# A change to a kernel

A Trainium2 kernel in raw Bass. Each change is traced through the code before it is run; then its result is given, and at the end why.

## The inputs

From the reference program:

~~~python
D_MODEL = 2048
BATCH = 1
SEQ = 256
DEPTH = 1
HEAD_DIM = 64
NSA_WIDTH = D_MODEL // 2
NSA_HEADS = NSA_WIDTH // HEAD_DIM
NSA_KV_HEADS = NSA_HEADS // 4
NSA_KV_WIDTH = NSA_KV_HEADS * HEAD_DIM
CMP_BLOCK = 32
CMP_STRIDE = 16
CMP_HIDDEN = 4 * HEAD_DIM
SEL_BLOCK = 64
SEL_TOPK = 16
WINDOW = 512
Q_BLOCK = 128
SEL_FORCE = 1.0e4
MLSTM_WIDTH = D_MODEL // 4
MLSTM_HEADS = 4
MLSTM_HEAD_DIM = MLSTM_WIDTH // MLSTM_HEADS
MLSTM_CHUNK = 64
MLSTM_CONV = 4
CONV_CHANNELS = D_MODEL // 4
CONV_WIDTH = 31
MIX_WIDTH = NSA_WIDTH + MLSTM_WIDTH + CONV_CHANNELS
IN_SPLITS = (NSA_WIDTH, NSA_KV_WIDTH, NSA_KV_WIDTH, NSA_KV_WIDTH, NSA_KV_WIDTH, NSA_KV_WIDTH, NSA_KV_WIDTH, 3 * NSA_HEADS, MLSTM_WIDTH, MLSTM_WIDTH, MLSTM_WIDTH, MLSTM_WIDTH, MLSTM_HEADS, MLSTM_HEADS, 2 * CONV_CHANNELS)
IN_WIDTH = sum(IN_SPLITS)
N_GROUPS = 4
EXPERTS_PER_GROUP = 8
N_EXPERTS = N_GROUPS * EXPERTS_PER_GROUP
EXPERT_HIDDEN = D_MODEL // 4
TOP_K_INNER = 2
MOE_BLOCK = 128
NORM_EPS = 1e-6
~~~

The reference program's inputs, by name, type and shape:

~~~text
x: float32 [1, 256, 2048]
attn_norm_g: float32 [1, 2048]
w_in: float32 [1, 2048, 5688]
cmp_pos_k: float32 [1, 32, 64]
cmp_w1_k: float32 [1, 2048, 256]
cmp_w2_k: float32 [1, 256, 64]
cmp_pos_v: float32 [1, 32, 64]
cmp_w1_v: float32 [1, 2048, 256]
cmp_w2_v: float32 [1, 256, 64]
nsa_out_g: float32 [1, 1024]
mlstm_conv_w: float32 [1, 4, 1024]
mlstm_conv_b: float32 [1, 1024]
mlstm_i_bias: float32 [1, 4]
mlstm_f_bias: float32 [1, 4]
mlstm_out_g: float32 [1, 512]
conv_w: float32 [1, 31, 512]
conv_b: float32 [1, 512]
conv_ln_g: float32 [1, 512]
conv_ln_b: float32 [1, 512]
w_out: float32 [1, 2048, 2048]
ffn_norm_g: float32 [1, 2048]
router_w_group: float32 [1, 2048, 4]
router_b_group: float32 [1, 4]
router_w_expert: float32 [1, 2048, 32]
router_b_expert: float32 [1, 4, 8]
expert_w_gate: float32 [1, 32, 2048, 512]
expert_w_up: float32 [1, 32, 2048, 512]
expert_w_down: float32 [1, 32, 512, 2048]
final_norm_g: float32 [2048]
~~~

## The kernel

This version passes the check below. Parts that the changes do not touch are left out, as marked.

~~~python
from contextlib import ExitStack
import concourse.bass as bass
import numpy as np
from concourse import mybir
F32 = mybir.dt.float32
I32 = mybir.dt.int32
ALU = mybir.AluOpType
ACT = mybir.ActivationFunctionType
AX = mybir.AxisListType.X
P = 128
T = 256
TT = T // P
D = 2048
DK = D // P
DH = 64
HEADS, GROUPS, HPG = 16, 4, 4
# ... lines 17 to 20 left out
EPS, LN_EPS = 1e-6, 1e-5
NEG = -1.0e30
E, EG, EI = 32, 4, 8
SLOTS = 64
# ... lines 25 to 31 stand in the diff
STEP = [(q, i) for q, quad in enumerate(QUADS) for i in range(len(quad))]
NV = len(STEP)
FIRST = [STEP.index((q, 0)) for q in range(len(QUADS))]
GATHER_LATE = [GROUP_ORDER[q] in ("fixed", "twin") for q in range(len(QUADS))]
# ... lines 36 to 48 stand in the diff
            wide += 1
        else:
            yield small
            small += 1
RANK_AT = list(ranks())
def column_of(s):
    q, i = STEP[s]
    return sum(QUADS[q][:i])
def place_of(s):
    return STEP[s][0] % 2, column_of(s)
def scatters_at(s):
    q, i = STEP[s]
    twin = STEP[TWIN][0]
    if q in (0, twin):
        return []
    if q == twin + 1:
# ... lines 65 to 73 left out
ADDS = [(s, *g) for s in range(NV) for g in scatters_at(s)]
# ... lines 75 to 99 left out
COL = dict(zip(WIDTH, np.cumsum([0] + list(WIDTH.values()))[:-1].tolist()))
# ... lines 101 to 109 left out
        elif part in ("w1k", "w1v"):
# ... lines 111 to 130 left out
OUT_SLOTS = [(1, 2), (3, 4), (0, 5), (1, 2)]
OUT_DMAS = 10
OUT_ORDER = [(0, 1), (1, 1), (0, 0), (1, 0), (2, 1), (2, 0), (3, 1), (3, 0)]
CHUNK_SLOT = [3, 4, 0, 5, 1, 2]
# ... lines 135 to 167 left out
def build(nc, x, attn_norm_g, w_in, cmp_pos_k, cmp_w1_k, cmp_w2_k, cmp_pos_v, cmp_w1_v, cmp_w2_v, nsa_out_g,
# ... lines 169 to 171 left out
    with ExitStack() as ctx:
        def sb(name, shape, dt=F32, stack=ctx):
            return stack.enter_context(nc.sbuf_tensor(name, shape, dt))
        def sem(name):
            return ctx.enter_context(nc.semaphore(name))
        PS = ctx.enter_context(nc.psum_tensor("PS", [P, 8, 512], F32))
# ... lines 178 to 183 left out
        before = sb("before", [P, P])
        small_c = sb("small_c", [P, 8])
        EPS_C, LN_EPS_C, ONE_C, ZERO_C = (small_c[:, i:i + 1] for i in range(4))
# ... lines 187 to 240 left out
        Y2 = sb("Y2", [P, 2, D])
        XG = sb("XG", [P, 2, DK, P])
        xn = sb("xn", [P, TT, DK, P])
        sel = sb("sel", [P, TT, P])
        selw = sb("selw", [P, TT, P])
# ... lines 246 to 252 stand in the diff
        rt = sb("rt", [P, 16, TT])
        rank = sb("rank", [P, TT, E])
        wgt = sb("wgt", [P, TT, E])
        rank_p = sb("rank_p", [P, TT, NV])
# ... lines 257 to 260 left out
        order_i = sb("order_i", [1, NV], I32)
        sort_c = sb("sort_c", [E, 3])
        fold4 = sb("fold4", [P, 64])
# ... lines 264 to 276 stand in the diff
        fold = hTe[:, 0, 0:EG + E]
        past_picks = ro[:, :, :, :].rearrange("p a t n -> p (a t n)")
        last_sw, last_y = past_picks[:, 0:T], past_picks[:, T:T + 512]
# ... lines 280 to 383 left out
        slots_ready = sem("slots_ready")
        wgt_ready = sem("wgt_ready")
        sort_turned = sem("sort_turned")
# ... lines 387 to 394 stand in the diff
        g_saved = sem("g_saved")
        w_used = [sem(f"w_used{c}") for c in range(CHUNKS)]
        h_saved = sem("h_saved")
        h_turned_e = sem("h_turned_e")
        silu_done = sem("silu_done")
        hid_ready = sem("hid_ready")
        y_saved_a = sem("y_saved_a")
        y_saved_d = sem("y_saved_d")
        sw_filled = sem("sw_filled")
        sw_saved = sem("sw_saved")
        sc_filled = sem("sc_filled")
        sc_added = sem("sc_added")
        ov_loaded = [sem(f"ov_loaded{c}") for c in range(CHUNKS)]
# ... lines 408 to 430 left out
        def whole(slot):
            if slot == RESULTS:
                return Y2[:, :, :].rearrange("p a n -> p (a n)")
            return spare[:, :] if slot == SPARE else ring_flat[:, slot, :]
        def weight_rows(slot, j):
            if slot == ASIDE:
                return aside_halves[j // 4][:, 512 * (j % 4):512 * (j % 4) + 512]
            return whole(slot)[:, 512 * j:512 * j + 512]
# ... lines 439 to 453 left out
        for first, _ in OUT_SLOTS:
# ... lines 455 to 457 left out
        def _(sp):
# ... lines 459 to 468 left out
            for n, name in enumerate(SLABS):
# ... lines 470 to 474 left out
                if name == "small":
                    gate = COL["gate"]
                    ig = COL["mi"]
                    sp.dma_start(dst[:, :, 0:48], w_in_v[:, :, gate:gate + 48]).then_inc(small_loaded, 16)
# ... lines 479 to 484 left out
            def load_chunk(e, n, c):
                g = CHUNKS * n + c
                if n and held_by(g) is not None:
                    m, d = divmod(held_by(g), CHUNKS)
                    sp.wait_ge(w_used[d], m + 1)
# ... lines 490 to 492 left out
            for m, pair in enumerate(OUT_SLOTS):
                if m < 3:
                    sp.wait_ge(unit_done, max(last_use[s] for s in pair))
# ... lines 496 to 501 left out
                for half, s in enumerate(pair):
                    cols = slice(512 * m + 256 * half, 512 * m + 256 * half + 256)
                    for p in range(2):
                        for g in range(2):
                            sp.dma_start(ring[64 * g:64 * g + 64, s, 4 * p:4 * p + 4, :],
                                         wo_heads[p, g, :, :, cols]).then_inc(w_loaded[pair[0]], 16)
                    sp.dma_start(ring[:, s, 8:16, :], wo_rest[:, :, cols]).then_inc(w_loaded[pair[0]], 16)
            for c in range(1, CHUNKS - 1):
# ... lines 510 to 514 left out
            load_chunk(E - STATIC, 0, CHUNKS - 1)
            for n in range(1, STATIC):
                for c in range(1, CHUNKS):
                    if SLOT_OF[CHUNKS * n + c] == ASIDE:
# ... lines 519 to 522 left out
            def overflow():
                sp.wait_ge(blocks_ready, 3)
                wanted = sp.value_load(blk_i[0:1, 3 * BLOCKS:3 * BLOCKS + 1], min_val=0, max_val=BLOCKS)
                with sp.If(wanted > 0):
                    with sp.Fori(0, BLOCKS) as b:
                        with sp.If(wanted > b):
                            e = sp.value_load(blk_i[0:1, bass.ds(b, 1)], min_val=0, max_val=E - 1)
                            for c in range(CHUNKS):
                                sp.wait_ge(w_used[c], E - 1)
                            for c in range(CHUNKS):
# ... lines 533 to 535 left out
                            sp.sem_inc(ov_left, 1)
                        with sp.Else():
                            for c in range(CHUNKS):
                                sp.sem_inc(ov_loaded[c], CHUNK_INC)
# ... lines 540 to 547 stand in the diff
            sp.dma_start(fin_g[:, :], final_norm_g.partition_broadcast(P)).then_inc(fing_loaded, 16)
            for t in range(TT):
                for cols in range(2):
                    sp.wait_ge(fin_ready, 2 * t + cols + 1)
# ... lines 552 to 555 left out
        def _(pool):
            done = [0]
            def step(ins):
                done[0] += 1
                ins.then_inc(const_step, 1)
                pool.wait_ge(const_step, done[0])
            def triangle(tile, base, fill, col, row, op=ALU.is_ge):
                step(pool.affine_select(out=tile, in_=tile, compare_op=op, fill=fill, base=base,
                                        pattern=[[col, tile.shape[1]]], channel_multiplier=row))
# ... lines 565 to 576 left out
            for i in range(2):
                step(pool.iota(dist[:, i, :], [[1, P]], base=-P * (1 - i), channel_multiplier=-1,
                               allow_small_or_imprecise_dtypes=True))
            triangle(dist[:, 1, :], 0, NEG, -1, 1)
            for t in range(TT):
                step(pool.iota(dist_c[:, t, :], [[16, 16]], base=31 - P * t, channel_multiplier=-1,
# ... lines 583 to 589 left out
            step(pool.iota(countdown[:, :], [[-1, E]], base=E, channel_multiplier=0,
                           allow_small_or_imprecise_dtypes=True))
            step(pool.iota(slot_id[:, :], [[1, SLOTS]], base=0, channel_multiplier=0,
                           allow_small_or_imprecise_dtypes=True))
            step(pool.iota(row_id[:, :], [[0, 1]], base=0, channel_multiplier=1,
# ... lines 595 to 601 left out
            for r in (0, 64):
                copy = pool.tensor_copy(fold[r:r + EG + E, :], ident[r:r + EG + E, r:r + EG + E])
                if r == 0:
                    step(copy)
# ... lines 606 to 612 stand in the diff
            step(pool.iota(SORT_TIE, [[0, 1]], base=E, channel_multiplier=-1, allow_small_or_imprecise_dtypes=True))
            triangle(SORT_TIE, E - STATIC - 1, -1.0, 0, -1)
            step(pool.iota(SORT_ADD, [[0, 1]], base=STATIC - E, channel_multiplier=1,
# ... lines 616 to 618 left out
            while v < NV:
                n = 1
                while v + n < NV and RANK_AT[v + n] == RANK_AT[v] + n:
                    n += 1
                step(pool.iota(rank_at[:, v:v + n], [[1, n]], base=RANK_AT[v], channel_multiplier=0,
                               allow_small_or_imprecise_dtypes=True))
# ... lines 625 to 635 stand in the diff
        @block.tensor
        def _(pe):
            def keep_warm(bank, times, n=14):
                for _ in range(times):
# ... lines 640 to 881 left out
            def out_part(v, features, first, last):
# ... lines 883 to 885 left out
                for k in features:
                    if k in (0, 4):
                        pe.wait_ge(attn_out, HPG * (STEPS.index((k // 4, t)) + 1))
# ... lines 889 to 892 left out
            def out_halves(features, half):
                for v in (6, 7):
                    m, t = OUT_ORDER[v]
                    slot = OUT_SLOTS[m][half]
# ... lines 897 to 1009 left out
            def gather(q, f):
                n = 8 * q + f
                if f >= 2:
                    pe.wait_ge(g_saved, n - 1)
                for k in (2 * f, 2 * f + 1):
                    for t in range(TT):
                        mm = pe.matmul(PS[:, 6 + f % 2, (k % 2) * P:(k % 2) * P + rows_of_group(q)], xn[:, t, k, :],
                                       sel[:, t, 0:rows_of_group(q)], start=(t == 0), stop=(t == TT - 1))
                mm.then_inc(g_filled, 1)
            def gate_up(c, part=0, column=0, width=SLOTS, slots=None, bank=0):
                gate_slot, up_slot = (CHUNK_SLOT[c // 2 * 2], CHUNK_SLOT[c // 2 * 2 + 1]) if slots is None else slots
                for j in range(4):
                    x_ = XG[:, part, 4 * c + j, column:column + width]
                    gate = pe.matmul(PS[0:width, bank, :], x_, weight_rows(gate_slot, 4 * (c % 2) + j),
                                     start=(c == 0 and j == 0), stop=(c == 3 and j == 3))
                    up = pe.matmul(PS[64:64 + width, bank, :], x_, weight_rows(up_slot, 4 * (c % 2) + j),
                                   start=(c == 0 and j == 0), stop=(c == 3 and j == 3))
                return gate, up
# ... lines 1028 to 1046 left out
            def down(c, width=SLOTS, slot=None):
                slot = CHUNK_SLOT[c] if slot is None else slot
# ... lines 1049 to 1066 left out
            def scatter(n, blocks=(0, 1)):
                at, buf, t, cols = ADDS[n]
                if 0 in blocks:
                    pe.wait_ge(y_saved_a, filled_by(n))
                    pe.wait_ge(y_saved_d, filled_by(n))
# ... lines 1072 to 1075 left out
                for b in blocks:
                    mm = pe.matmul(PS[:, 4 + 2 * cols + b, :], SW[0:rows, buf, t * P:(t + 1) * P],
                                   Y2[0:rows, buf, (2 * cols + b) * 512:(2 * cols + b + 1) * 512], start=True, stop=True)
                if 1 in blocks:
                    mm.then_inc(sc_filled, 1)
            def turn_weights(s):
                q = STEP[s][0]
                n = added_at(s + 1)
                pe.wait_ge(selw_ready, q + 1)
                if added_by(n, 1):
                    pe.wait_ge(sc_added, added_by(n, 1))
                rows = rows_of_group(q)
                for t in range(TT):
                    mm = pe.transpose(PS[0:rows, 6, t * P:(t + 1) * P], selw[:, t, 0:rows], ident[:, :])
                mm.then_inc(sw_filled, 1)
                turns[0] += 1
            def turn_last_weights():
# ... lines 1093 to 1097 left out
                mm.then_inc(sw_filled, 1)
                turns[0] += 1
            def scatter_last():
                pe.wait_ge(y_saved_a, NV)
                pe.wait_ge(y_saved_d, NV)
                pe.wait_ge(sw_saved, len(QUADS) + 1)
                pe.wait_ge(sc_added, NG - 4)
                for t in range(TT):
                    for b in range(4):
                        mm = pe.matmul(PS[:, 4 * (1 - t) + b, :], last_sw[32 * b:32 * b + 32, t * P:(t + 1) * P],
                                       last_y[32 * b:32 * b + 32, :], start=True, stop=True)
# ... lines 1109 to 1115 stand in the diff
                return chunk_here(s, c // 2 * 2), chunk_here(s, c // 2 * 2 + 1)
            def gate_ups(s, c):
                part, column = STEP[s][0] % 2, column_of(s)
                if WIDTH_AT[s] == 32:
                    gate, up = gate_up_small(c, part, column, pair_here(s, c))
                else:
                    gate, up = gate_up(c, part, column, WIDTH_AT[s], pair_here(s, c))
# ... lines 1123 to 1137 stand in the diff
                    scatter(n)
                if not ahead and behind:
                    scatter(behind[0], (0,))
                pe.wait_ge(h_saved, s + 1)
                if s:
                    pe.wait_ge(hid_ready, s)
                hidden_turn(WIDTH_AT[s]).then_inc(h_turned_e, 1)
                if not ahead and behind:
                    scatter(behind[0], (1,))
                elif behind:
                    for n in behind:
                        scatter(n)
            def downs(s):
                pe.wait_ge(hid_ready, s + 1)
                if s:
# ... lines 1153 to 1169 stand in the diff
                if added_by(added_at(FIRST[q]), 1):
                    pe.wait_ge(sc_added, added_by(added_at(FIRST[q]), 1))
            def gather_all(q):
                gather_room(q)
                for f in range(8):
                    gather(q, f)
            def first_gate_ups(q):
                if q:
                    if FIRST[q] == TWIN:
# ... lines 1179 to 1195 stand in the diff
                pe.wait_ge(xn_ready, 4 * TT + 1)
                for f in range(3):
                    gather(0, f)
                for c in range(4):
                    pe.wait_ge(g_saved, 2 * c + 2)
                    gate_ups(0, c)
# ... lines 1202 to 1207 left out
                    for f in range(2 * c + 3, min(2 * c + 5, 8)):
                        gather(0, f)
                    if c == 1:
                        block_starts()
            def gates_of(s):
                if STEP[s][1] == 0:
                    first_gate_ups(STEP[s][0])
                else:
                    for c in range(4):
                        gate_ups(s, c)
            def next_gather(s):
                q, i = STEP[s]
                if i == len(QUADS[q]) - 1 and q + 1 < len(QUADS) and not GATHER_LATE[q]:
                    gather_all(q + 1)
            def overflow():
                wanted = pe.value_load(blk_i[0:1, 3 * BLOCKS:3 * BLOCKS + 1], min_val=0, max_val=BLOCKS)
                with pe.If(wanted > 0):
                    with pe.Fori(0, BLOCKS) as b:
                        with pe.If(wanted > b):
# ... lines 1227 to 1229 left out
                            pe.wait_ge(y_saved_a, NV - 1)
                            pe.wait_ge(y_saved_d, NV - 1)
# ... lines 1232 to 1248 left out
                            for c in range(4):
                                _, up = gate_up(c)
                            up.then_inc(ov_pe, 1)
# ... lines 1252 to 1260 left out
                            for i in range(4):
# ... lines 1262 to 1264 left out
                                for c in range(2):
                                    mm = pe.matmul(PS[:, OV_BANK[i] + c, :], SW[0:SLOTS, OV_BUF, t * P:(t + 1) * P],
                                                   Y2[0:SLOTS, OV_BUF, (2 * cols + c) * 512:(2 * cols + c + 1) * 512],
# ... lines 1268 to 1274 left out
            for s in range(NV):
                if s == STATIC:
                    pe.wait_ge(blocks_ready, 3)
                if s == NV - 1:
                    overflow()
                    for c in range(4):
# ... lines 1281 to 1283 left out
                        gate_ups(s, c)
                        if c < 2:
                            scatter(EARLY + c)
                    pe.wait_ge(h_saved, s + 1)
                    pe.wait_ge(hid_ready, s)
# ... lines 1289 to 1296 stand in the diff
                    pe.wait_ge(slots_ready, 4)
                    hidden_turn(WIDTH_AT[s]).then_inc(h_turned_e, 1)
                    turn_weights(s)
                    keep_warm(3, 1)
                    downs(s)
                    continue
                if s == FIRST[1] - 1:
                    gather_room(1)
                    gather(1, 0)
                    gather(1, 1)
                    turned_hidden(s)
                    gather(1, 2)
                    gather(1, 3)
                    downs(s)
# ... lines 1311 to 1320 stand in the diff
            scatter_last()
        @block.scalar
        def _(act):
# ... lines 1324 to 1327 left out
            with nc.allow_non_contiguous_dma(reason="a norm's weights, one column per feature block"):
                load_rows(attn_gc[:, :], attn_norm_g[0].rearrange("(k p) -> p k", p=P), gain_first)
            act_n = [0]
            def step(ins):
                act_n[0] += 1
                ins.then_inc(act_step, 1)
                act.wait_ge(act_step, act_n[0])
            act.wait_ge(consts_ready, 1)
            step(act.activation(st[:, 2:3], EPS_C, ACT.Sqrt, bias=ZERO_C))
            for t in range(TT):
                act.wait_ge(x_loaded[t], 16)
                step(act.activation(hn[:, t, :], x1[:, t, :], ACT.Square, bias=ZERO_C, accum_out=st[:, t:t + 1]))
            act.activation(st[:, 2:4], st[:, 0:2], ACT.Sqrt, bias=EPS_C, scale=1.0 / D).then_inc(rstd_step, 1)
            act.wait_ge(gain_first, 16)
            for k in range(DK):
                if k // 2 % 2:
                    act.wait_ge(h_turned, k // 2 + 1)
                    ins = act.activation(hT[:, k, :], PS[:, 2 + (k // 2) % 6, (k % 2) * T:(k % 2 + 1) * T], ACT.Copy,
# ... lines 1346 to 1375 left out
            def conv_silu():
                act.wait_ge(mconv_step, 8 * ML_TAPS)
                act.activation(mqk, mqk, ACT.Silu, bias=ZERO_C).then_inc(mconv_out, 1)
            @piece
            def forget_logs():
                act.wait_ge(f_in, 1)
                act.activation(ml[:, 1, :, :], ml[:, 0, :, :], ACT.Exp, bias=ZERO_C).then_inc(lf_exp, 1)
                act.wait_ge(lf_exp, 1)
                act.activation(ml[:, 2, :, :], ml[:, 1, :, :], ACT.Ln, bias=ONE_C).then_inc(lf_log, 1)
            @piece
            def ln_std():
                act.wait_ge(ln_sq, 1)
                act.activation(pT[:, 0, 0:T], PS[:, 6, 0:T], ACT.Sqrt, bias=LN_EPS_C).then_inc(ln_root, 1)
# ... lines 1389 to 1395 left out
            def decays():
# ... lines 1397 to 1402 left out
                act.activation(ml[:, 8, :, :], ml[:, 9, :, :], ACT.Exp, bias=ZERO_C).then_inc(decay_ready, 1)
# ... lines 1404 to 1422 left out
            def hidden_save():
                act.wait_ge(hid_turned, 1)
                act.activation(hid[:, 256:512], PS[:, 4, 0:256], ACT.Copy).then_inc(hidT_ready, 1)
            @piece
            def compressed_save():
# ... lines 1428 to 1431 left out
                act.activation(vcs[0:CMP_N, :, :], PS[0:CMP_N, 6, 0:256].rearrange("n (g d) -> n g d", g=GROUPS),
                               ACT.Copy).then_inc(cmp_saved, 1)
# ... lines 1434 to 1480 left out
            def exponents(s, saves):
# ... lines 1482 to 1494 left out
                act.activation(sc_c[:, u, :, :, :], sc_c[:, u, :, :, :], ACT.Exp, bias=ZERO_C).then_inc(cmp_exp, 1)
            def turned_saves(s, j):
# ... lines 1497 to 1499 left out
                for g in range(2):
# ... lines 1501 to 1503 left out
                    act.activation(pT_of[n % 2][0:rows, g, :], PS[0:rows, 4 + g, :], ACT.Copy).then_inc(pT_ready, 1)
            def head_saves(s):
                p, t = STEPS[s]
                act.wait_ge(pv_done, PAIRS_BY[s + 1])
                act.activation(mix[:, 4 * p:4 * p + 4, t * P:(t + 1) * P],
                               PS[:, 6 + s % 2, :].rearrange("d (i q) -> d i q", i=HPG), ACT.Copy).then_inc(o_saved, 1)
# ... lines 1510 to 1517 left out
            def head_root(s):
                act.wait_ge(oms_done, s + 1)
                act.activation(PS[:, 6 + s % 2, :], PS[:, 6 + s % 2, :], ACT.Sqrt, bias=EPS_C).then_inc(oroot, 1)
# ... lines 1521 to 1532 left out
            act.activation(mo[:, :, :], mo[:, :, :], ACT.Sigmoid, bias=ZERO_C).then_inc(mo_gated, 1)
# ... lines 1534 to 1540 left out
            def copy_chunk(m):
                for f in range(2 * m, 2 * m + 2):
                    act.wait_ge(xn_turned, f + 1)
                    act.activation(xnT[:, 2 * f:2 * f + 2, :], PS[:, 2 + f % 2, :].rearrange("p (k n) -> p k n", k=2),
                                   ACT.Copy).then_inc(xnT_ready, 1)
            for v in range(4 * TT):
# ... lines 1547 to 1553 left out
                act.activation(Hs[:, :], x1[:, t, m * 512:(m + 1) * 512], ACT.Square,
                               bias=ZERO_C, accum_out=ssq[:, t, m:m + 1]).then_inc(ffn_ssq, 1)
            act.wait_ge(ffn_summed, 1)
            act.activation(st[:, 8:10], st[:, 6:8], ACT.Sqrt, bias=EPS_C, scale=1.0 / D).then_inc(ffn_root, 1)
# ... lines 1558 to 1560 left out
            act.activation(lg_t[64:64 + EG + E, :], PS[64:64 + EG + E, 0, 0:T], ACT.Copy).then_inc(logits_saved, 1)
# ... lines 1562 to 1564 left out
            act.activation(flat, flat, ACT.Copy, scale=st[:, 9:10]).then_inc(xn_ready, 1)
            act.wait_ge(route_max, 1)
            act.activation(rt[:, 10, :], rt[:, 9, :], ACT.Exp, bias=ZERO_C).then_inc(route_exp, 1)
            act.activation(ro[:, 7, :, 0:EG], ro[:, 6, :, 0:EG], ACT.Exp, bias=ZERO_C).then_inc(route_exp, 1)
            def save_gather(q, f):
                rows = rows_of_group(q)
                act.activation(XG[:, q % 2, 2 * f:2 * f + 2, 0:rows],
                               PS[:, 6 + f % 2, 0:T].rearrange("p (k n) -> p k n", k=2)[:, :, 0:rows],
                               ACT.Copy).then_inc(g_saved, 1)
            def save_overflow(f):
                act.activation(XG[:, 0, 2 * f:2 * f + 2, 0:SLOTS],
                               PS[:, 6 + f % 2, :].rearrange("p (k n) -> p k n", k=2)[:, :, 0:SLOTS],
# ... lines 1577 to 1587 stand in the diff
                    act.wait_ge(hid_ready, s)
# ... lines 1589 to 1599 stand in the diff
                if WIDTH_AT[s] == 32:
                    for b in range(2):
                        mm = act.activation(Y2[r:r + 32, buf, 512 * b:512 * b + 512], PS[32 * b:32 * b + 32, 2, :], ACT.Copy)
                    mm.then_inc(y_saved_a, 1)
                    return
                act.activation(Y2[r:r + WIDTH_AT[s], buf, 0:1024],
                               PS[0:WIDTH_AT[s], 2:4, :].rearrange("p a b -> p (a b)"), ACT.Copy).then_inc(y_saved_a, 1)
            def weights(q):
                act.wait_ge(sw_filled, q + 1)
                rows = rows_of_group(q)
                act.activation(SW[0:rows, q % 2, :], PS[0:rows, 6, 0:T], ACT.Copy).then_inc(sw_saved, 1)
            def gathered(q, steps=range(8)):
                for f in steps:
                    act.wait_ge(g_filled, 8 * q + f + 1)
                    save_gather(q, f)
            def overflow():
                act.wait_ge(blocks_ready, 3)
                wanted = act.value_load(blk_i[0:1, 3 * BLOCKS:3 * BLOCKS + 1], min_val=0, max_val=BLOCKS)
                with act.If(wanted > 0):
                    with act.Fori(0, BLOCKS) as b:
                        with act.If(wanted > b):
# ... lines 1621 to 1624 left out
                            act.activation(SW[0:64, OV_BUF, :], PS[0:64, 6, 0:T], ACT.Copy).then_inc(ov_act, 1)
                            act.wait_ge(ov_pe, b * OV_PE + 10)
                            act.activation(Hs[:, :], PS[:, 0, :], ACT.Copy).then_inc(ov_act, 1)
                            act.wait_ge(ov_pe, b * OV_PE + 11)
                            act.activation(sg[:, :, :], HT[:, :, 0:SLOTS], ACT.Silu, bias=ZERO_C).then_inc(ov_act, 1)
                            act.wait_ge(ov_pe, b * OV_PE + 12)
                            for half in range(2):
                                act.activation(Y2[0:64, OV_BUF, 1024 * half:1024 * (half + 1)],
                                               PS[64 * half:64 * half + 64, 2:4, :].rearrange("p a b -> p (a b)"),
                                               ACT.Copy).then_inc(ov_act, 1)
# ... lines 1635 to 1638 left out
            for s in range(NV):
                q, i = STEP[s]
                if s == NV - 1:
# ... lines 1642 to 1649 stand in the diff
                    gathered(1, range(2, 4))
                    result(s)
                    gathered(1, range(4, 8))
                    continue
# ... lines 1654 to 1661 stand in the diff
                result(s)
                if i == 0 and q:
                    weights(q)
                if s == NV - 2:
                    act.wait_ge(sw_filled, len(QUADS) + 1)
                    act.activation(last_sw, PS[:, 6, 0:T], ACT.Copy).then_inc(sw_saved, 1)
                if last and GATHER_LATE[q]:
                    gathered(q + 1)
            step(act.activation(st[:, 12:13], EPS_C, ACT.Sqrt, bias=ZERO_C))
            square = XG[:, :, :, :].rearrange("p a k n -> p (a k n)")
            for n in range(4):
                t, cols = n // 2, n % 2
                act.wait_ge(sc_added, NG - 3 + n)
                act.activation(square[:, 1024 * n:1024 * (n + 1)], x1[:, t, 1024 * cols:1024 * (cols + 1)], ACT.Square,
                               bias=ZERO_C, accum_out=ssq[:, t, cols:cols + 1]).then_inc(fin_ssq, 1)
                if cols == 1:
                    act.wait_ge(fin_sum, t + 1)
                    act.activation(st[:, 12 + t:13 + t], st[:, 10 + t:11 + t], ACT.Sqrt, bias=EPS_C, scale=1.0 / D)\
                        .then_inc(fin_root, 1)
        @block.vector
        def _(dve):
            dve_n = [0]
            def step(ins):
                dve_n[0] += 1
                ins.then_inc(dve_step, 1)
                dve.wait_ge(dve_step, dve_n[0])
# ... lines 1688 to 1700 left out
            dve.tensor_tensor(diag[:, 0, 0:T].rearrange("p (t n) -> p t n", t=TT),
                              ident[:, :].unsqueeze(1).broadcast_to([P, TT, P]),
                              st[:, 4:6].unsqueeze(2).broadcast_to([P, TT, P]), ALU.mult).then_inc(rstd_step, 1)
# ... lines 1704 to 1746 left out
            dve.wait_ge(unit_saved, units_with("small"))
# ... lines 1748 to 1765 left out
            dve.tensor_tensor(cacc, cacc, pT[:, 0:1, 0:T].broadcast_to([P, CT, T]), ALU.mult).then_inc(ln_done, 1)
# ... lines 1767 to 1780 left out
            for b in range(2):
                for g in range(GROUPS):
                    for half in range(2):
                        r = 64 * (g % 2)
                        base = kcv[r:r + 64, 2 * b + g // 2, :]
# ... lines 1786 to 1820 left out
            def biases(s):
# ... lines 1822 to 1846 left out
                dve.tensor_tensor(sc_c[:, u, :, :, :], sc_c[:, u, :, :, :],
                                  low.unsqueeze(3).broadcast_to([P, 2, HPG, 16]), ALU.add).then_inc(cmp_shifted, 1)
            def gated(s):
# ... lines 1850 to 1852 left out
                gate = gates[:, t, 24 * p:24 * p + 24].rearrange("p (g i b) -> p g i b", g=2, i=HPG)
# ... lines 1854 to 1922 left out
            dve.tensor_tensor(roww[:, :, :], roww[:, :, :],
                              ffn_gc[:, :, :].rearrange("p c j -> p (c j)").unsqueeze(2)
                              .broadcast_to([P, DK, EG + E]), ALU.mult).then_inc(roww_ready, 1)
# ... lines 1926 to 1982 left out
            HT = PS[:, 1, :].rearrange("p (k n) -> p k n", k=4)
            def add_scattered(n):
                at, buf, t, cols = ADDS[n]
# ... lines 1986 to 1990 left out
            def runs(q):
                s, left = FIRST[q], len(QUADS[q])
                while left:
# ... lines 1994 to 1997 left out
                    s, left = s + n, left - n
            def select(q):
                table = rank_p if q else rank
                for t in range(TT):
                    for v, col, n, w in runs(q):
                        ins = dve.tensor_tensor(
                            sel[:, t, col:col + n * w].rearrange("p (a b) -> p a b", a=n),
                            slot_1[:, 0:w].unsqueeze(1).broadcast_to([P, n, w]),
                            table[:, t, v:v + n].unsqueeze(2).broadcast_to([P, n, w]), ALU.is_equal)
                    ins.then_inc(sel_ready, 1)
            def weigh(q):
                table = wgt_p if q else wgt
                dve.wait_ge(sel_ready, TT * (q + 1))
                for t in range(TT):
                    for v, col, n, w in runs(q):
                        ins = dve.tensor_tensor(
                            selw[:, t, col:col + n * w].rearrange("p (a b) -> p a b", a=n),
                            sel[:, t, col:col + n * w].rearrange("p (a b) -> p a b", a=n),
                            table[:, t, v:v + n].unsqueeze(2).broadcast_to([P, n, w]), ALU.mult)
                ins.then_inc(selw_ready, 1)
            dve.wait_ge(slots_ready, 1)
# ... lines 2019 to 2026 left out
            dve.wait_ge(slots_ready, 2)
# ... lines 2028 to 2036 left out
            step(dve.tensor_tensor(sort_k[:, 2, :], perm[:, :], width_at[:, :], ALU.mult))
# ... lines 2038 to 2040 left out
            for r in (1, 2):
                listed(dve.scalar_tensor_tensor(out=more, in0=n_tok, scalar=float(r * SLOTS), in1=more,
# ... lines 2043 to 2053 left out
            dve.wait_ge(wgt_ready, 1)
            weigh(0)
            dve.wait_ge(sort_turned, 1)
            dve.tensor_copy(rw_t[:, :, :].rearrange("e a b -> e (a b)"), PS[0:E, 5, :]).then_inc(sort_ready, 1)
# ... lines 2058 to 2065 stand in the diff
            listed(dve.tensor_copy(first, PS[0:E, 5, 0:1]))
            listed(dve.tensor_tensor(end, first, more, ALU.add))
            listed(dve.tensor_scalar(own[:, 0, :], number, first, None, ALU.is_ge))
            listed(dve.scalar_tensor_tensor(out=own[:, 2, :], in0=number, scalar=end, in1=own[:, 0, :],
                                            op0=ALU.is_lt, op1=ALU.mult))
            listed(dve.tensor_scalar(own[:, 1, :], number, first, float(SLOTS), ALU.subtract, ALU.mult))
# ... lines 2072 to 2080 left out
            def overflow():
                dve.wait_ge(blocks_ready, 3)
                dve.wait_ge(sw_filled, len(QUADS) + 1)
                wanted = dve.value_load(blk_i[0:1, 3 * BLOCKS:3 * BLOCKS + 1], min_val=0, max_val=BLOCKS)
                with dve.If(wanted > 0):
                    with dve.Fori(0, BLOCKS) as b:
                        with dve.If(wanted > b):
                            e = dve.value_load(blk_i[0:1, bass.ds(b, 1)], min_val=0, max_val=E - 1)
                            for t in range(TT):
                                dve.scalar_tensor_tensor(out=sel[:, t, 0:SLOTS], in0=slot_id[:, :],
                                                         scalar=blk_f[:, bass.ds(b + BLOCKS, 1)],
                                                         in1=rank[:, t, bass.ds(e, 1)].broadcast_to([P, SLOTS]),
                                                         op0=ALU.add, op1=ALU.is_equal).then_inc(ov_step, 1)
                            dve.wait_ge(ov_step, b * TT + TT)
                            for t in range(TT):
                                ins = dve.tensor_tensor(selw[:, t, 0:SLOTS], sel[:, t, 0:SLOTS],
# ... lines 2097 to 2103 stand in the diff
                                y = x1[:, i // 2, (i % 2) * 1024:(i % 2 + 1) * 1024]
                                dve.tensor_tensor(y, PS[:, OV_BANK[i]:OV_BANK[i] + 2, :].rearrange("p a b -> p (a b)"), y,
                                                  ALU.add).then_inc(ov_dve, 1)
# ... lines 2107 to 2113 left out
            for s in range(NV):
                q, i = STEP[s]
                if s == NV - 1:
                    overflow()
                w, (buf, r) = WIDTH_AT[s], place_of(s)
# ... lines 2119 to 2134 stand in the diff
                        ins = dve.tensor_copy(Y2[r:r + 32, buf, 512 * b:512 * b + 512], PS[32 * b:32 * b + 32, 2, :])
                    ins.then_inc(y_saved_d, 1)
                else:
                    dve.tensor_copy(Y2[r:r + w, buf, 1024:2048],
                                    PS[64:64 + w, 2:4, :].rearrange("p a b -> p (a b)")).then_inc(y_saved_d, 1)
                if s == NV - 3:
                    dve.wait_ge(sw_filled, len(QUADS))
                    dve.tensor_copy(selw[:, :, 0:HELD].rearrange("p t (a n) -> p t a n", n=32),
                                    selw[:, :, HELD:P].unsqueeze(2).broadcast_to([P, TT, HELD // 32, 32]))\
                        .then_inc(selw_ready, 1)
                if i == len(QUADS[q]) - 2 and q + 1 < len(QUADS):
                    dve.wait_ge(sw_filled, q + 1)
                    select(q + 1)
                    weigh(q + 1)
# ... lines 2149 to 2195 left out
~~~

## The check

Each version is built for the chip and then run in the instruction-level simulator with its race detector on. The run must end, and the outputs must be finite and agree with the reference within bounds. A version can fail by a data race, a semaphore race, a deadlock, NaN or inf, wrong values, a read of memory that it has not written, or a refusal by the build. The simulator fills memory that was never written with NaN and refuses most reads of bytes that still belong to an earlier tile. The race detector takes semaphore waits and drains, with what follows from them, as order. Queue order serves between TensorE's matmuls and transposes, except in the row-tile case below; on another engine it does not order a compute instruction's write after an earlier compute instruction's read, whatever the distance. It also counts as data races, when nothing orders them, two engines on one PSUM bank and 32-partition quadrant, reads included; two matmuls from different row tiles of one tiling mode into one bank and quadrant; and two Pool instructions in which different Q7 cores both read or both write the same 16 partitions, the cores being counted from each operand's start partition. A wait on an engine's compute instruction covers its earlier compute instructions. Most reads of SBUF or PSUM bytes last written under another tensor's name are refused, padding included.

## Change 1, to the kernel above

~~~diff
--- before.py
+++ after.py
@@ -25,7 +25,7 @@
 RING = 6
 CHUNKS = 6
 BLOCKS = 9
-KINDS = {"fixed": [32, 32], "twin": [64, 64], "pair": [64, 64], "mixed": [64, 32, 32], "small": [32] * 4}
+KINDS = {"fixed": [32, 32], "twin": [128], "pair": [64, 64], "mixed": [64, 32, 32], "small": [32] * 4}
 GROUP_ORDER = ["fixed", "small", "mixed", "twin", "small", "mixed", "mixed", "mixed", "mixed", "mixed", "mixed"]
 QUADS = [KINDS[kind] for kind in GROUP_ORDER]
 STATIC = 2
@@ -36,13 +36,12 @@
 TWIN_BANK = 3
 TWIN = FIRST[GROUP_ORDER.index("twin")]
 WIDTH_AT = [width for quad in QUADS for width in quad]
-LOAD = [v - (v > TWIN) for v in range(NV)]
 def ranks():
     wide, small = 1, 1 + sum(w == 64 for q in range(1, len(QUADS)) if GROUP_ORDER[q] != "twin" for w in QUADS[q])
     for s in range(NV):
         if s < STATIC:
             yield E - STATIC + s
-        elif s in (TWIN, TWIN + 1):
+        elif s == TWIN:
             yield 0
         elif WIDTH_AT[s] == 64:
             yield wide
@@ -246,7 +245,7 @@
         SW = sb("SW", [P, 2, T])
         Hs = sb("Hs", [P, 512])
         sg = sb("sg", [P, 4, SLOTS])
-        hTe = sb("hTe", [P, 4, SLOTS])
+        hTe = sb("hTe", [P, 4, P])
         fin_g = sb("fin_g", [P, D])
         ro = sb("ro", [P, 12, TT, E])
         lg = sb("lg", [P, TT, EG + E])
@@ -264,13 +263,12 @@
         SORT_MUL, SORT_TIE, SORT_ADD = (sort_c[:, i:i + 1] for i in range(3))
         rank_at = sb("rank_at", [E, NV])
         width_at = sb("width_at", [E, NV])
-        twin_off = sb("twin_off", [P, NV])
         ovt = sb("ovt", [E, 7])
         own = sb("own", [E, 3, BLOCKS])
         blk_f = sb("blk_f", [P, 3 * BLOCKS])
         blk_i = sb("blk_i", [1, 3 * BLOCKS + 1], I32)
         blk_n = sb("blk_n", [1, 1])
-        slot_1 = sb("slot_1", [P, SLOTS])
+        slot_1 = sb("slot_1", [P, P])
         aside_halves = [fin_g[:, :], XG[:, 1, :, :].rearrange("p k n -> p (k n)")]
         xnT = XG[:, :, :, :].rearrange("p a k n -> p (a k n)").rearrange("p (k n) -> p k n", k=DK)
         lg_t = sg[:, :, :].rearrange("p a b -> p (a b)")
@@ -387,8 +385,6 @@
         sort_ready = sem("sort_ready")
         sort_spread = sem("sort_spread")
         order_ready = sem("order_ready")
-        twin_gate = sem("twin_gate")
-        twin_down = sem("twin_down")
         selw_ready = sem("selw_ready")
         sel_ready = sem("sel_ready")
         g_filled = sem("g_filled")
@@ -540,8 +536,7 @@
             for n in range(STATIC, E):
                 if n == E - 1:
                     overflow()
-                v = LOAD.index(n)
-                e = sp.value_load(order_i[0:1, v:v + 1], min_val=0, max_val=E - 1)
+                e = sp.value_load(order_i[0:1, n:n + 1], min_val=0, max_val=E - 1)
                 for c in range(CHUNKS):
                     load_chunk(bass.ds(e, 1), n, c)
             sp.wait_ge(w_used[2], 2)
@@ -606,7 +601,7 @@
                 else:
                     copy.then_inc(fold_ready, 1)
             pool.wait_ge(fold_ready, 1)
-            pool.iota(slot_1[:, :], [[1, SLOTS]], base=1, channel_multiplier=0,
+            pool.iota(slot_1[:, :], [[1, P]], base=1, channel_multiplier=0,
                       allow_small_or_imprecise_dtypes=True).then_inc(slots_ready, 1)
             step(pool.memset(SORT_MUL, 32.0))
             triangle(SORT_MUL, E - STATIC - 1, 0.0, 0, -1)
@@ -625,11 +620,10 @@
                 v += n
             step(pool.memset(width_at[:, :], float(SLOTS)))
             for v in range(NV):
-                if WIDTH_AT[v] != SLOTS and (v == 0 or WIDTH_AT[v - 1] == SLOTS):
-                    n = next((m for m in range(v, NV) if WIDTH_AT[m] == SLOTS), NV)
+                if WIDTH_AT[v] == 32 and (v == 0 or WIDTH_AT[v - 1] != 32):
+                    n = next((m for m in range(v, NV) if WIDTH_AT[m] != 32), NV)
                     step(pool.memset(width_at[:, v:n], 32.0))
-            step(pool.memset(twin_off[:, :], 0.0))
-            pool.memset(twin_off[:, TWIN + 1:TWIN + 2], -float(SLOTS)).then_inc(slots_ready, 1)
+            pool.memset(width_at[:, TWIN:TWIN + 1], float(P)).then_inc(slots_ready, 1)
             for h in range(2):
                 pool.tensor_tensor(fold4[:, 32 * h:32 * h + 32], ident[:, 64 * h:64 * h + 32],
                                    ident[:, 64 * h + 32:64 * h + 64], ALU.add).then_inc(slots_ready, 1)
@@ -1109,7 +1103,7 @@
                         if b % 2:
                             mm.then_inc(sc_filled, 1)
             def chunk_here(s, c):
-                g = CHUNKS * LOAD[s] + c
+                g = CHUNKS * s + c
                 pe.wait_ge(e_loaded[SLOT_OF[g]], PLACED[g] + (slot_total + [0, 0, 0])[SLOT_OF[g]])
                 return SLOT_OF[g]
             def pair_here(s, c):
@@ -1123,15 +1117,22 @@
                 if c % 2:
                     gate.then_inc(w_used[c - 1], 1)
                     up.then_inc(w_used[c], 1)
-            def twin_gates(c):
-                q, slots = STEP[TWIN][0], pair_here(TWIN, c)
-                _, up = gate_up(c, q % 2, 0, SLOTS, slots)
-                if c == 3:
-                    up.then_inc(twin_gate, 1)
-                gate, up = gate_up(c, q % 2, SLOTS, SLOTS, slots, TWIN_BANK)
-                if c % 2:
-                    gate.then_inc(w_used[c - 1], 1)
-                    up.then_inc(w_used[c], 1)
+            def twin_gates():
+                for c in range(4):
+                    w = chunk_here(TWIN, c)
+                    for j in range(8):
+                        k = 8 * (c // 2) + j
+                        mm = pe.matmul(PS[:, TWIN_BANK if c % 2 else 0, :], XG[:, STEP[TWIN][0] % 2, k, :],
+                                       weight_rows(w, j), start=(k == 0), stop=(k == 15))
+                    mm.then_inc(w_used[c], 1)
+            def twin_down(c, slot):
+                w = whole(slot).rearrange("p (j n) -> p j n", j=2)
+                for j in range(2):
+                    k = 2 * (c - 4) + j
+                    for b in range(4):
+                        mm = pe.matmul(PS[:, b, :], hTe[:, k, :], w[:, j, 512 * b:512 * b + 512],
+                                       start=(k == 0), stop=(k == 3))
+                return mm
             def turned_hidden(s):
                 ahead, behind = split_adds(s)
                 for n in ahead:
@@ -1153,17 +1154,17 @@
                     pe.wait_ge(y_saved_a, s)
                     pe.wait_ge(y_saved_d, s)
                 for c in range(4, 6):
-                    if WIDTH_AT[s] == 32:
+                    if s == TWIN:
+                        mm = twin_down(c, chunk_here(s, c))
+                    elif WIDTH_AT[s] == 32:
                         mm = down_small(c, chunk_here(s, c))
                     else:
                         mm = down(c, WIDTH_AT[s], chunk_here(s, c))
                     if s == NV - 1 and c == 4:
                         mm.then_inc(w_used[c], 1)
                         keep_warm(3, 2)
-                    elif s != TWIN:
+                    else:
                         mm.then_inc(w_used[c], 1)
-                    elif c == 5:
-                        mm.then_inc(twin_down, 1)
             def gather_room(q):
                 pe.wait_ge(sel_ready, TT * (q + 1))
                 pe.wait_ge(sw_saved, q)
@@ -1179,17 +1180,23 @@
                         wide = max(s for s in range(TWIN) if WIDTH_AT[s] == SLOTS)
                         pe.wait_ge(y_saved_a, wide + 1)
                         pe.wait_ge(y_saved_d, wide + 1)
-                    left = list(range(4 if q == 1 else 0, 8)) if GATHER_LATE[q - 1] else []
+                        turn_weights(TWIN)
+                        pe.wait_ge(g_saved, 8 * q + 8)
+                        twin_gates()
+                        gather_room(q + 1)
+                        gather(q + 1, 0)
+                        gather(q + 1, 1)
+                        return
+                    left = list(range(4 if q == 1 else 2, 8)) if GATHER_LATE[q - 1] else []
                     if q > 1 and left:
                         gather_room(q)
                     for c in range(4):
                         while left and left[0] < 2 * c + 3:
                             gather(q, left.pop(0))
                         pe.wait_ge(g_saved, 8 * q + 2 * c + 2)
-                        if FIRST[q] == TWIN:
-                            twin_gates(c)
-                        else:
-                            gate_ups(FIRST[q], c)
+                        if c == 0 and FIRST[q] == TWIN + 1:
+                            pe.wait_ge(y_saved_a, TWIN + 1)
+                        gate_ups(FIRST[q], c)
                     return
                 keep_warm(7, 1, 8)
                 pe.wait_ge(sel_ready, TT)
@@ -1289,8 +1296,7 @@
                     hidden_turn(32).then_inc(h_turned_e, 1)
                     downs(s)
                     continue
-                if s != TWIN + 1:
-                    gates_of(s)
+                gates_of(s)
                 if s == 0:
                     keep_warm(3, 1)
                     pe.wait_ge(h_saved, 1)
@@ -1311,10 +1317,8 @@
                     continue
                 turned_hidden(s)
                 next_gather(s)
-                if s == TWIN:
-                    pe.wait_ge(h_saved, s + 2)
                 downs(s)
-                if STEP[s][1] == 0:
+                if STEP[s][1] == 0 and s != TWIN:
                     turn_weights(s)
                 if s == NV - 2:
                     turn_last_weights()
@@ -1577,11 +1581,11 @@
                                ACT.Copy).then_inc(ov_act, 1)
             HT = PS[:, 1, :].rearrange("p (k n) -> p k n", k=4)
             def hidden(s):
-                if s == TWIN:
-                    act.wait_ge(twin_gate, 1)
-                else:
-                    act.wait_ge(w_used[3], LOAD[s] + 1)
-                act.activation(Hs[:, :], PS[:, TWIN_BANK if s == TWIN + 1 else 0, :], ACT.Copy).then_inc(h_saved, 1)
+                act.wait_ge(w_used[3], s + 1)
+                act.activation(Hs[:, :], PS[:, 0, :], ACT.Copy).then_inc(h_saved, 1)
+            def twin_gated():
+                act.wait_ge(w_used[2], TWIN + 1)
+                act.activation(Hs[:, :], PS[:, 0, :], ACT.Silu, bias=ZERO_C).then_inc(silu_done, 1)
             def gated(s):
                 act.wait_ge(h_turned_e, s + 1)
                 if s:
@@ -1589,11 +1593,12 @@
                 act.activation(sg[:, :, 0:WIDTH_AT[s]], HT[:, :, 0:WIDTH_AT[s]], ACT.Silu, bias=ZERO_C)\
                     .then_inc(silu_done, 1)
             def result(s):
+                act.wait_ge(w_used[5], s + 1)
+                buf, r = place_of(s)
                 if s == TWIN:
-                    act.wait_ge(twin_down, 1)
-                else:
-                    act.wait_ge(w_used[5], LOAD[s] + 1)
-                buf, r = place_of(s)
+                    act.activation(Y2[:, buf, 0:1024], PS[:, 0:2, :].rearrange("p a b -> p (a b)"), ACT.Copy)\
+                        .then_inc(y_saved_a, 1)
+                    return
                 if s == NV - 1:
                     act.activation(last_y[0:64, :], PS[0:64, 2, :], ACT.Copy).then_inc(y_saved_a, 1)
                     return
@@ -1642,8 +1647,14 @@
                     overflow()
                 if s == 0:
                     gathered(0)
-                if s != TWIN + 1:
-                    hidden(s)
+                if s == TWIN:
+                    weights(q)
+                    twin_gated()
+                    gathered(q + 1, range(2))
+                    result(s)
+                    gathered(q + 1, range(2, 8))
+                    continue
+                hidden(s)
                 if s == FIRST[1] - 1:
                     gathered(1, range(2))
                     gated(s)
@@ -1654,8 +1665,6 @@
                 gated(s)
                 if s == 0:
                     weights(0)
-                if s == TWIN:
-                    hidden(s + 1)
                 last = i == len(QUADS[q]) - 1 and q + 1 < len(QUADS)
                 if last and not GATHER_LATE[q]:
                     gathered(q + 1)
@@ -2058,8 +2067,7 @@
             dve.wait_ge(sort_spread, 1)
             spread_t = PS[:, 4, 0:256].rearrange("p (a t n) -> p a t n", a=2, t=TT)
             dve.tensor_copy(order_i[:, :], PS[0:1, 4, 256:256 + NV]).then_inc(order_ready, 1)
-            step(dve.tensor_tensor(rank_p[:, :, :], spread_t[:, 0, :, 0:NV],
-                                   twin_off[:, :].unsqueeze(1).broadcast_to([P, TT, NV]), ALU.add))
+            step(dve.tensor_copy(rank_p[:, :, :], spread_t[:, 0, :, 0:NV]))
             step(dve.tensor_copy(wgt_p[:, :, :], spread_t[:, 1, :, 0:NV]))
             dve.wait_ge(blocks_pe, 1)
             number = slot_id[0:E, 0:BLOCKS]
@@ -2097,7 +2105,7 @@
                                                         wgt[:, t, bass.ds(e, 1)].broadcast_to([P, SLOTS]), ALU.mult)
                             ins.then_inc(ov_sel, 1)
                             dve.wait_ge(ov_act, b * OV_ACT + 11)
-                            dve.tensor_tensor(hTe[:, :, :], HT[:, :, SLOTS:2 * SLOTS], sg[:, :, :], ALU.mult)\
+                            dve.tensor_tensor(hTe[:, :, 0:SLOTS], HT[:, :, SLOTS:2 * SLOTS], sg[:, :, :], ALU.mult)\
                                 .then_inc(ov_dve, 1)
                             for i in range(4):
                                 dve.wait_ge(ov_pe, b * OV_PE + (13 + i))
@@ -2119,16 +2127,25 @@
                 ahead, behind = split_adds(s)
                 for n in ahead:
                     add_scattered(n)
+                if s == TWIN:
+                    dve.wait_ge(sw_filled, q + 1)
+                    select(q + 1)
+                    weigh(q + 1)
                 dve.wait_ge(silu_done, s + 1)
-                up = w if w == 32 else SLOTS
-                dve.tensor_tensor(hTe[:, :, 0:w], HT[:, :, up:up + w], sg[:, :, 0:w], ALU.mult).then_inc(hid_ready, 1)
+                if s == TWIN:
+                    dve.wait_ge(w_used[3], s + 1)
+                    dve.tensor_tensor(Hs[:, :], PS[:, TWIN_BANK, :], Hs[:, :], ALU.mult).then_inc(h_saved, 1)
+                    dve.wait_ge(h_turned_e, s + 1)
+                    dve.tensor_copy(hTe[:, :, :], HT).then_inc(hid_ready, 1)
+                else:
+                    up = w if w == 32 else SLOTS
+                    dve.tensor_tensor(hTe[:, :, 0:w], HT[:, :, up:up + w], sg[:, :, 0:w], ALU.mult).then_inc(hid_ready, 1)
                 for n in behind:
                     add_scattered(n)
+                dve.wait_ge(w_used[5], s + 1)
                 if s == TWIN:
-                    dve.wait_ge(twin_down, 1)
-                else:
-                    dve.wait_ge(w_used[5], LOAD[s] + 1)
-                if s == NV - 1:
+                    dve.tensor_copy(Y2[:, buf, 1024:2048], PS[:, 2:4, :].rearrange("p a b -> p (a b)")).then_inc(y_saved_d, 1)
+                elif s == NV - 1:
                     dve.tensor_copy(last_y[64:128, :], PS[64:128, 2, :]).then_inc(y_saved_d, 1)
                 elif w == 32:
                     for b in (2, 3):
~~~

### Trace

1. Hunks, in the diff's order.
- KINDS: the twin group becomes one step of width 128, so NV falls from 33 to 32 = E. FIRST = 0, 2, 6, 9, 10, …; TWIN = 9, alone in group 3.
- LOAD goes; ranks yields 0 once.
- hTe becomes [P,4,128] and slot_1 [P,128]. twin_off, twin_gate and twin_down go.
- SP indexes order_i by n. Pool fills width_at[TWIN] with 128 under slots_ready.
- PE: chunk_here uses s. The new twin_gates uses banks 0 and 3, and the new twin_down uses banks 0 to 3. downs and first_gate_ups change. turn_weights(TWIN) moves to before the gates.
- ACT: twin_gated, result(TWIN), and weights(3) moved early.
- DVE: select and weigh for group 4 move to the start of TWIN, then an Hs product and an hTe copy. rank_p becomes a plain copy.

2. Setup. slots_ready still gets one increment from the iota, one from the last width_at memset and two from fold4, so the waits at 1, 2 and 4 keep their counts. The width_at memsets before it are stepped with a wait each. The 32-wide runs now stop at any entry that is not 32; entry 9 first gets 64.0, then 128.0. The 128 slot numbers of slot_1 are all written before select(3) uses `slot_1[:, 0:w]`. hTe grows 1024 bytes per partition and slot_1 256, less about 128 for twin_off; the total cannot be formed from the printed lines.

3. Loads. With 32 steps and 32 experts, g = 6s + c on PE matches SP's n. w_used[c] at TWIN: twin_gates increments 0, 1, 2, 3 once each and downs increments 4 and 5 once, giving s + 1. ACT's and DVE's waits on w_used[5] >= 10 are therefore met.

4. Twin gates. c = 0 and 2 carry gate rows k = 0..7 and 8..15 into bank 0; c = 1 and 3 carry up rows into bank 3. Each bank has start at k = 0 and stop at k = 15, so each is one group of its own. Is bank 0 free? hidden(8) read it, and turned_hidden(8) waited on h_saved >= 9. Bank 3 was last read by step 6's 64-wide result; `pe.wait_ge(y_saved_a, wide + 1)` with wide = 6, and its y_saved_d twin, close that.

5. Twin hidden. ACT writes Hs after w_used[2] >= 10, when PE has passed hidden_turn(8). DVE waits on silu_done >= 10 and w_used[3] >= 10, reads only one PSUM tensor (bank 3) and multiplies into Hs. h_saved reaches 10, which turned_hidden(9) awaits. The hidden_turn body is left out. DVE copies HT to all of hTe, and hid_ready becomes 10. The down matmuls then overwrite banks 0 (ACT's read precedes h_saved through silu_done), 1 and 3 (DVE's reads precede hid_ready), and 2 (`y_saved >= 9`). Ordered.

6. Deadlock? ACT at TWIN waits for sw_filled >= 4, which PE increments in turn_weights(9) before anything of this step. DVE's select(4) waits on the same count. PE's gather_room(4) wants sel_ready >= 10 and sw_saved >= 4; both follow. gathered(4, 0..1) precedes result(9), and PE issues those two gathers before turned_hidden. No cycle appears.

7. The moved turn_weights. It writes `PS[0:rows, 6, t * P:(t + 1) * P]`, bank 6, columns 0 to 255. Who used bank 6 last? Group 2 is "mixed", not late, so next_gather(8) runs gather_all(3) just before downs(8). gather(3, f) writes bank 6 + f % 2, so f = 6 writes bank 6, columns 0 to 255, and ACT's save_gather(3, 6) reads them. Must that read finish before the transpose?

8. The waits of PE after gather(3, 6), one by one:
- gather(3, 7) has n = 31 and waits on g_saved >= 30. That is the saves with indices 0..29, namely (3, 0) to (3, 5). Save (3, 6) is the 31st.
- downs(8): hid_ready >= 9. DVE gives it after silu_done >= 9, from ACT's gated(8). ACT's order at s = 8 is hidden, gated, gathered(3), result, so gated(8) stands before the save.
- downs(8): y_saved_a and y_saved_d >= 8, step 7's results, earlier still. The chunk waits are on SP's loads, whose printed release is w_used from PE.
- first_gate_ups(3): y_saved >= 7, earlier again.
- turn_weights(9): selw_ready >= 4, from DVE's weigh(3) at the end of s = 7.
- turn_weights(9): sc_added by added_at(10). scatters_at returns [] for the twin's group, so this is the count gather_room(3) already awaited before gather(3, 0).

9. None of these reaches save (3, 6). The wait that would, `pe.wait_ge(g_saved, 8 * q + 8)` = 32, stands in the line after turn_weights(TWIN). In the version before, the transpose came after downs(TWIN), behind the gates' g_saved waits up to 8q + 8, so this is a wait the move lost. The Trainium skill's PSUM page asks for semaphore guards by bank and quadrant between TensorE and ScalarE; here the same bytes are even involved. A late save would also store transposed weights in XG.

10. Could ACT's own order help? weights(3) follows gathered(3) on ACT, but it is a reader that comes after the transpose; it does not hold PE back. The write therefore stays unordered with the earlier read. Bank 7's save (3, 7) is not touched by the transpose.

11. Remaining places. gather(4, 0) and (4, 1) reuse banks 6 and 7 after sw_saved >= 4 and g_saved >= 32. In group 4, `left` starts at 2, and PE awaits y_saved_a >= 10 before reusing bank 0, which result(9) reads. select(4) rewrites sel after gather(3), and weigh(4) rewrites selw after the transpose, both through sw_filled >= 4. `hTe[:, :, 0:SLOTS]` in the overflow matches sg's shape. No second fault is seen in the printed lines.

12. Weighing: the counts and the new twin arithmetic hold, and the SBUF total is the unseen risk. The bank 6 transpose at step 9 against ACT's save_gather(3, 6) has no ordering chain on any schedule, so the race detector is expected to report it. The forecast is a data race.

Verdict before the run: it fails with a data race (chance of passing: 7 in 100).

### Result

The version failed with a data race.

~~~text
PsumBankConflict: PSUM bank conflict (core 0): PE WRITE(PS) and the earlier Activation READ(PS) both use PSUM bank 6, partitions 0-31, and nothing orders them: the earlier instruction is Activation instruction #315 and engine PE is only synchronized with Activation instructions through #314.
Prior Instruction I-6762 : ACT Activation wait:S[g_filled]>=31 out=[dt.float32@XG_set+3584:[[4096, 128], [1, 256]]] in=[dt.float32@PS_set+3072:[[4096, 128], [1, 256]], 0, 1, 0] func=ActivationFunctionType.Copy  update:S[g_saved]++1
Current Instruction I-3868 :  PE Matmult wait:S[sc_added]>=7 out=[dt.float32@PS_set+3072:[[4096, 128], [1, 128]]] in=[dt.float32@ident_set:[[128, 128], [1, 128]], dt.float32@selw_set:[[256, 128], [1, 128]]] start_tensor_calc=True stop_tensor_calc=True is_transpose=True tile_size=(128, 128) tile_position=(0, 0) 
~~~

## Trying a fix

Step 9 found this. Instruction #315, waiting on g_filled >= 31, is save_gather(3, 6) reading bank 6; the PE transpose waiting on sc_added >= 7 is turn_weights(TWIN). PE's g_saved >= 30 reaches only #314. The wait for 32 must precede the transpose.

~~~diff
--- before.py
+++ after.py
@@ -1181,6 +1181,6 @@
                         pe.wait_ge(y_saved_a, wide + 1)
                         pe.wait_ge(y_saved_d, wide + 1)
+                        pe.wait_ge(g_saved, 8 * q + 8)
                         turn_weights(TWIN)
-                        pe.wait_ge(g_saved, 8 * q + 8)
                         twin_gates()
                         gather_room(q + 1)
~~~

With g_saved >= 32 first, both saves of group 3 end before bank 6 is rewritten. ACT makes them in gathered(3), ahead of result(8) and weights(3), from gathers PE has already issued, so no cycle arises. No count or size changes. The left-out hidden_turn at width 128 and a fault hidden behind this stop remain the risks; the printed twin lines otherwise look ordered, so a pass is likely. Chance of passing: 83 in 100.

The patched version passed the check.

The pass confirms that the moved wait closes the bank 6 race and shows no deadlock or second fault; it was not run on a chip. It is a cure. The cause's "must" is too strong: 31 suffices for this read. The forecast's "both saves of group 3" is false: there are eight, and two were not yet awaited. Given up is only overlap of the transpose with save (3, 7), in bank 7.

## Why change 1 failed

In the starting kernel `turn_weights` ran after `downs(TWIN)`, behind the gate waits `8 * q + 2 * c + 2`, up to 32. Those waits, meant for XG, also protected bank 6.

The rule is in the check: two engines on one PSUM bank and quadrant need an order. The Trainium skill's PSUM page agrees: a TensorE write and a ScalarE read there collide unarbitrated, so a chip would be harmed whenever they overlap; not run.

The trace in hindsight. Steps 7 to 9 decided it: bank 6, `save_gather(3, 6)` as the 31st save, and a wait that reaches only 30. One slip: step 8 calls the saves with indices 0..29 "namely (3, 0) to (3, 5)", while those are only indices 24..29 and 0..23 belong to groups 0 to 2; the last save reached, (3, 5), is right, so the finding stands.

Step 8's equality of the `sc_added` counts rests on `added_at`, whose body is left out; the finding does not depend on it, since the message reports PE's order with Activation with this wait included. Step 5 says the `hidden_turn` body is left out.

The patched version settles step 6's deadlock question for the check only. No second fault was named.

To carry over. When an engine's access to a PSUM bank is moved earlier past semaphore waits, list the last access of each other engine to that bank and quadrant, and count whether the waits still ahead of the moved access reach it, the last pieces of a gather included.
